# A change to a kernel

A Trainium2 kernel in raw Bass. Each change is traced through the code before it is run; then its result is given, and at the end why.

## The inputs

From the reference program:

~~~python
D_MODEL = 1024
BATCH = 1
SEQ = 2048
DEPTH = 2
DEC_BATCH = 8
DEC_SEQ = 8
PAST_LEN = 8192
PAGE_SIZE = 128
N_EVEN = (DEPTH + 1) // 2
N_ODD = DEPTH // 2
HEAD_DIM = 64
H_FOX = 8
H_RET = 8
FOX_W = H_FOX * HEAD_DIM
RET_W = H_RET * HEAD_DIM
MIX_W = FOX_W + RET_W
EVEN_IN = 3 * FOX_W + H_FOX + 3 * RET_W + MIX_W
EVEN_SPLITS = [FOX_W, 2 * FOX_W, 3 * FOX_W, 3 * FOX_W + H_FOX, 3 * FOX_W + H_FOX + RET_W, 3 * FOX_W + H_FOX + 2 * RET_W, 3 * FOX_W + H_FOX + 3 * RET_W]
Q_BLOCK = 128
RET_CHUNK = 128
ROPE_BASE = 10000.0
LRU_W = D_MODEL
LRU_BLOCKS = 8
LRU_BW = LRU_W // LRU_BLOCKS
CONV_W = 4
LRU_C = 8.0
PLE_DIM = 256
NORM_EPS = 1e-6
NEG_INF = -1e30
kernel_name = 'fox_retention_rglru_hybrid_step'
F32 = jnp.float32
~~~

The reference program's inputs, by name, type and shape:

~~~text
x_prompt: float32 [1, 2048, 1024]
x_sample: float32 [8, 8, 1024]
cache_fox_k: float32 [1, 640, 128, 8, 64]
cache_fox_v: float32 [1, 640, 128, 8, 64]
cache_fox_logf: float32 [1, 640, 128, 8]
page_table: int32 [8, 64]
state_ret: float32 [1, 8, 8, 64, 64]
state_lru_h: float32 [1, 8, 1024]
state_lru_conv: float32 [1, 8, 3, 1024]
p_prompt: float32 [2, 1, 2048, 256]
p_sample: float32 [2, 8, 8, 256]
norm_w: float32 [2, 1024]
w_in_even: float32 [1, 1024, 4104]
b_forget: float32 [1, 8]
ret_gn_w: float32 [1, 512]
w_out_even: float32 [1, 1024, 1024]
w_in_odd: float32 [1, 1024, 2048]
conv_w: float32 [1, 4, 1024]
conv_b: float32 [1, 1024]
gate_r_w: float32 [1, 8, 128, 128]
gate_r_b: float32 [1, 1024]
gate_i_w: float32 [1, 8, 128, 128]
gate_i_b: float32 [1, 1024]
lru_lambda: float32 [1, 1024]
w_out_odd: float32 [1, 1024, 1024]
ple_proj: float32 [2, 256, 1024]
ple_norm_w: float32 [2, 1024]
ple_gate_w: float32 [2, 1024, 1024]
final_norm_w: float32 [1024]
~~~

## The kernel

This version passes the check below. Parts that the changes do not touch are left out, as marked.

~~~python
from contextlib import ExitStack
import numpy as np
import concourse.bass as bass
from concourse import mybir
F32 = mybir.dt.float32
F32R = mybir.dt.float32r
I32 = mybir.dt.int32
ACT = mybir.ActivationFunctionType
ALU = mybir.AluOpType
AX = mybir.AxisListType
P = 128
D = 1024
KC = D // P
SEQ = 2048
NB, NS = 8, 8
ROWS = NB * NS
PT = SEQ // P
T = PT + 1
LAST = T - 1
H, HD = 8, 64
W = H * HD
G = 512
EVEN_IN = 7 * W + H + W
PLE = 256
PAGE = 128
# ... lines 26 to 28 left out
class Count:
    def __init__(self, sem, per=1, ahead=None):
        self.sem, self.per, self.ahead = sem, per, LEAD * per if ahead is None else ahead
    def at(self, t, j=None):
        j = self.per - 1 if j is None else j
        value = t * self.per + j + (self.ahead + 1)
        assert (value if isinstance(value, int) else value.min_val) > 0, (self.sem, t, j)
        return self.sem, value
def lead(eng, *counts):
    for c in counts:
        eng.sem_inc(c.sem, c.ahead)
class Phase:
# ... lines 41 to 46 left out
    def sb(self, name, shape, dt=F32):
        return self.ctx.enter_context(self.nc.sbuf_tensor(f"{self.name}_{name}", shape, dt))
    def ps(self, name, shape, dt=F32):
        return self.ctx.enter_context(self.nc.psum_tensor(f"{self.name}_{name}", shape, dt))
    def sem(self, name):
        self.sems.append(self.nc.alloc_semaphore(f"{self.name}_{name}"))
        return self.sems[-1]
    def count(self, name, per=1, ahead=None):
        return Count(self.sem(name), per, ahead)
def each_tile(eng, step, tiles=T, unroll=2, peel=3):
# ... lines 57 to 59 left out
        for par in range(2):
# ... lines 61 to 63 left out
def static(t, bound):
    return isinstance(t, int) and t > bound
# ... lines 66 to 71 left out
class SplitWeights:
    def __init__(self, ph, pieces, bufs, more=()):
# ... lines 74 to 85 left out
    def make_high(self, act, first, end):
        for n in range(first, end):
            act.wait_ge(self.staged[n % self.bufs], 16 * (n // self.bufs + 1))
            act.copy(self.pieces[n][1], self.stage[n % self.bufs]).then_inc(self.high, 1)
# ... lines 90 to 94 left out
def in_proj(nc, io, half):
    with ExitStack() as ctx:
        ph = Phase(nc, ctx, f"in{half}")
        first = half == 0
# ... lines 99 to 124 left out
        ident = ph.sb("ident", [P, P]) if first else None
# ... lines 126 to 133 left out
        consts_in = ph.sem("consts_in")
# ... lines 135 to 154 left out
        def _(sp):
            for s in u_stored + z_stored:
                sp.sem_inc(s, 16)
            if first:
                sp.dma_start(ident[:, :], io["identity"]).then_inc(consts_in, 16)
                sp.dma_start(nw[:, :], io["norm_w"][0:1, :].broadcast_to([P, D])).then_inc(consts_in, 16)
                sp.dma_start(bf[:, :], io["b_forget"][0:1, :].broadcast_to([P, H])).then_inc(consts_in, 16)
# ... lines 162 to 194 left out
        def split_forget_act(act):
            act.wait_ge(wf_in, 16)
            act.copy(wv_hi[:, :, G:], wf_st[:, :, :]).then_inc(wf_split, 1)
# ... lines 198 to 201 left out
        def _(act):
            lead(act, sumsq, rms, hi_cut, *[evac[g] for g in by_act])
            def norm(t, i, par):
# ... lines 205 to 209 left out
            def cut(t, i, par):
# ... lines 211 to 213 left out
                act.copy(u_hi[:, par].rearrange("p k n -> p (k n)"), ps_t[:, :]).then_inc(hi_cut.sem, 1)
# ... lines 215 to 231 left out
        def _(dve):
            lead(dve, mean, rstd, xn_made, lo_cut, products, *[evac[g] for g in range(GN) if g not in by_act])
            def norm(t, i, par):
                dve.wait_ge(*sumsq.at(t))
                dve.tensor_scalar(stat[:, 1:2], stat[:, 0:1], 1.0 / D, EPS, ALU.mult, ALU.add).then_inc(mean.sem, 1)
# ... lines 237 to 248 left out
            def rotary(t, i, par):
# ... lines 250 to 261 left out
                dve.tensor_tensor(out[:, :, 1, :], prod_c[:, :, 1, :], prod_s[:, :, 0, :], ALU.add).then_inc(evac[rot].sem, 1)
            def step(t, i, par):
# ... lines 264 to 266 left out
                for g in range(GN):
                    if g == rot:
                        rotary(t, i, par)
                    elif g not in by_act:
                        dve.wait_ge(*z_done.at(t, g))
                        dve.wait_ge(z_stored[g], 16 * (t + 1))
                        if first:
                            dve.tensor_copy(z[:, g, 0:VF], ps_z[:, g, 0:VF])
                            dve.tensor_copy(z[:, g, VF:], ps_f[:, 0:G - VF])
                            dve.tensor_tensor(io["logit"][:, bass.ds(t, 1), :].rearrange("p o h -> p (o h)"), ps_f[:, G - VF:VF], bf[:, :],
                                              ALU.add).then_inc(evac[g].sem, 1)
                        else:
                            dve.tensor_copy(z[:, g, :], ps_z[:, g, :]).then_inc(evac[g].sem, 1)
            if first:
                dve.wait_ge(consts_in, 48)
# ... lines 282 to 288 left out
        def _(pe):
            lead(pe, turned, z_done)
            def turn(t):
# ... lines 292 to 321 left out
            if first:
                pe.wait_ge(consts_in, 48)
                turn(0)
            each_tile(pe, step)
def forget_gates(nc, io):
    with ExitStack() as ctx:
        ph = Phase(nc, ctx, "forget")
# ... lines 329 to 334 left out
        before = ph.sb("before", [P, P])
# ... lines 336 to 340 left out
        consts_in = ph.sem("consts_in")
# ... lines 342 to 349 left out
        def _(sp):
            for n, name in enumerate(["identity", "upper", "ones", "scan_mask"]):
                sp.dma_start(consts[:, n, :], io[name]).then_inc(consts_in, 16)
# ... lines 353 to 359 left out
        def _(dve):
# ... lines 361 to 367 left out
            dve.tensor_tensor_scan(before[:, :], consts[:, 3, :], total[:, :], 0.0, ALU.mult, ALU.add).then_inc(step_done, 1)
# ... lines 369 to 377 left out
        def _(act):
            act.activation(mag[:, :], flat, ACT.Abs).then_inc(act_done, 1)
            act.wait_ge(act_done, 1)
            act.activation(soft[:, :], mag[:, :], ACT.Exp, scale=-1.0).then_inc(act_done, 1)
# ... lines 382 to 384 left out
        def _(pe):
            pe.wait_ge(consts_in, 64)
            pe.wait_ge(step_done, 2)
            by_head = logf[:, 0:PT, :].rearrange("p t h -> p h t")
            pe.matmul(ps_in[:, :], consts[:, 1, :], by_head, start=True, stop=True)
            pe.matmul(ps_all[:, :], consts[:, 2, :], by_head, start=True, stop=True).then_inc(pe_done, 1)
            pe.wait_ge(step_done, 6)
            pe.transpose(ps_n[:, :], neg[:, :], consts[:, 0, :]).then_inc(pe_done, 1)
def fox_prompt(nc, io):
    with ExitStack() as ctx:
        ph = Phase(nc, ctx, "fox")
        GQ = SEQ // G
# ... lines 397 to 402 stand in the diff
                ng, dt = (g + 1, 0) if g + 1 < GQ else (0, 1)
                chunks = [] if dt and last else [(b, c) for b in range(ng * B4, ng * B4 + B4) for c in range(ng + 1)]
                first_n = 0 if dt else sum(B4 * (x + 1) for x in range(ng))
                st = B4 * (g + 1)
                wait_for = max(st - 2, 1)
                sent = 0
                for k in range(st + 2):
                    if k < st:
                        out.append(("score", g, s + k, k))
                        want = min(len(chunks), -(-len(chunks) * (k + 1) // wait_for))
                        while sent < want:
                            b, c = chunks[sent]
                            out.append(("look", dt, ng, b, c, first_n + sent))
                            sent += 1
                    if g and k == 1:
# ... lines 418 to 424 stand in the diff
                    if g == GQ - 2 and 2 <= k < 10 and not last:
                        out.append(("turn", 1, k - 2, u))
                        u += 1
                out.append(("keep", g))
                s += st
            return out + [("out", GQ - 1, u)]
        def opening():
            out = [("turn", 1, j, OPEN + j) for j in range(2 * GQ)]
            out += [("look", 1, 0, b, 0, b) for b in range(B4)]
            return out + [("top", 1, 0, XU - 2)]
        XU = 16
        OPEN = XU - 2 - 2 * GQ
        ident = ph.sb("ident", [P, P])
        mask = ph.sb("mask", [P, P])
        mask_t = ph.sb("mask_t", [P, P])
        nat = ph.sb("qk_natural", [P, 2, 2, PT, HD])
        q_a = ph.sb("q_a", [P, 2, SEQ], F32R)
# ... lines 442 to 453 stand in the diff
        ps_k = ph.ps("ps_k", [P, 4, G])
        ps_o = ph.ps("ps_o", [P, G])
        ps_x = ph.ps("ps_x", [P, G])
        consts_in = ph.sem("consts_in")
        head_in = [ph.sem(f"head_in{c}") for c in range(2)]
        v_in = [ph.sem(f"v_in{c}") for c in range(2)]
        cum_in = [ph.sem(f"cum_in{c}") for c in range(2)]
        rows_set = ph.sem("rows_set")
        ones_set = ph.sem("ones_set")
        stored = [ph.sem(f"stored{c}") for c in range(2)]
        looked = ph.count("looked", steps)
        look_masked = ph.count("look_masked", PT)
        maxed = ph.count("maxed", steps)
        topped = ph.count("topped", GQ)
        top_high = ph.count("top_high", GQ)
        top_low = ph.count("top_low", GQ)
        top_turned = ph.count("top_turned", GQ)
# ... lines 471 to 477 stand in the diff
        normed = ph.count("normed", GQ)
        turned = ph.count("turned", 2 * GQ)
        high_kept = ph.count("high_kept", 2 * GQ)
        low_kept = ph.count("low_kept", 2 * GQ)
        doubled = ph.count("doubled", 2 * GQ)
        x_read = ph.sem("odd_bank_read")
        pool_set = ph.sem("pool_rows_set")
        pool_passed = ph.sem("pool_passed")
# ... lines 486 to 491 stand in the diff
                    if kind in handlers:
                        handlers[kind](t, i, par, *rest)
            def step(t, i, par):
                one(t, i, par, schedule(static(t, H - 2)))
            return one, step
        def ahead(t, i, par, dt):
            return (t + 1, i + par, 1 - par) if dt else (t, i, par)
        def set_rows(eng, par, done):
            eng.memset(k_b[HD:P, par, :].bitcast(F32), 0.0)
            eng.memset(q_b[HD:P, par, :].bitcast(F32), 0.0).then_inc(done, 1)
            eng.wait_ge(done, 1)
            eng.memset(k_b[MROW:MROW + 2, par, :].bitcast(F32), 1.0)
            eng.memset(q_b[HD:HD + 2, par, :].bitcast(F32), 1.0).then_inc(done, 1)
        block = ctx.enter_context(nc.Block())
        @block.sync
# ... lines 507 to 520 stand in the diff
            fetch(1, 1)
            def step(t, i, par):
                sp.wait_ge(*normed.at(t))
                if not static(t + 2, H - 1):
                    fetch(t + 2, par)
                sp.dma_start(io["fo"][0:PT, :, bass.ds(t * HD, HD)].rearrange("t p d -> p t d"), out_sb[:, par]).then_inc(stored[par], 16)
            each_tile(sp, step, H, peel=2)
            for par in range(2):
# ... lines 529 to 535 stand in the diff
                c = slice((j // 2) * G, (j // 2 + 1) * G)
                pool.wait_ge(*high_kept.at(t, j))
                pool.wait_ge(*(doubled.at(t, j - 1) if j else doubled.at(t - 1)))
                pool.sem_inc(pool_passed, 1)
                if j % 2 == 0:
                    ins = pool.tensor_copy(q_b[0:HD, par, c], q_a[0:HD, par, c].bitcast(F32))
# ... lines 542 to 548 stand in the diff
        def _(act):
            lead(act, exped, o_copied, high_kept)
            act.sem_inc(x_read, OPEN)
            def top_keep(t, i, par, dt, g, u):
                t, i, par = ahead(t, i, par, dt)
                act.wait_ge(*top_turned.at(t, g))
                act.copy(q_b[MROW:MROW + 2, par, g * G:(g + 1) * G], ps_x[0:2, :]).then_inc(x_read, 1)
# ... lines 556 to 567 stand in the diff
                dst = q_a if j % 2 == 0 else k_a
                act.copy(dst[0:HD, par, (j // 2) * G:(j // 2 + 1) * G], ps_x[0:HD, :]).then_inc(high_kept.sem, 1)
            one, step = run({"top": top_keep, "score": exps, "keep": copy_out, "turn": turn})
            one(-1, -1, 1, opening())
            act.wait_ge(x_read, XU - 1)
            act.sem_inc(x_read, 1)
# ... lines 574 to 583 stand in the diff
                dve.wait_ge(*looked.at(t, n))
                if c == g:
                    dve.tensor_tensor(ps_n[:, n % 2, w - P:w], ps_n[:, n % 2, w - P:w], mask[:, :], ALU.add).then_inc(look_masked.sem, 1)
                    dve.wait_ge(*look_masked.at(t, b))
                dve.tensor_reduce(part_max[:, g % 2, b % B4, c:c + 1], ps_n[:, n % 2, 0:w], AX.X, ALU.max).then_inc(maxed.sem, 1)
            def make_top(t, i, par, dt, g, u):
                t, i, par = ahead(t, i, par, dt)
                dve.wait_ge(*maxed.at(t, sum(B4 * (x + 1) for x in range(g + 1)) - 1))
                dve.tensor_reduce(top[:, :], part_max[:, g % 2, :, 0:g + 1], AX.X, ALU.max).then_inc(topped.sem, 1)
                dve.wait_ge(*topped.at(t, g))
                dve.wait_ge(*(top_turned.at(t, g - 1) if g else top_turned.at(t - 1)))
                dve.tensor_scalar(neg_top[:, :, 0], top[:, :], -1.0, None, ALU.mult).then_inc(top_high.sem, 1)
                dve.wait_ge(*top_high.at(t, g))
                dve.scalar_tensor_tensor(out=neg_top[:, :, 1], in0=top[:, :], scalar=-1.0, in1=neg_top[:, :, 0].bitcast(F32),
                                         op0=ALU.mult, op1=ALU.subtract).then_inc(top_low.sem, 1)
            def mask_score(t, i, par, g, s, kt):
                if kt >= B4 * g:
# ... lines 601 to 606 stand in the diff
                dve.reciprocal(inv[:, :], x[:, :, HD]).then_inc(inverted.sem, 1)
                dve.wait_ge(*inverted.at(t, g))
                if g == 0:
                    dve.wait_ge(stored[par], 16 * (i + 1))
                dve.tensor_tensor(out_sb[:, par, g * B4:(g + 1) * B4, :], x[:, :, 0:HD],
                                  inv[:, :].unsqueeze(2).broadcast_to([P, B4, HD]), ALU.mult).then_inc(normed.sem, 1)
                dve.wait_ge(*normed.at(t, g))
                dve.sem_inc(x_read, 1)
            def turn(t, i, par, dt, j, u):
                t, i, par = ahead(t, i, par, dt)
                c = slice((j // 2) * G, (j // 2 + 1) * G)
                dve.wait_ge(*high_kept.at(t, j))
                dst = q_a[HD:P, par, c] if j % 2 == 0 else k_b[0:HD, par, c]
                high = (q_a if j % 2 == 0 else k_a)[0:HD, par, c].bitcast(F32)
# ... lines 621 to 633 stand in the diff
            def look(t, i, par, dt, g, b, c, n):
                t, i, par = ahead(t, i, par, dt)
                if n == 0:
                    pe.wait_ge(*doubled.at(t))
                    pe.wait_ge(*low_kept.at(t))
                    pe.wait_ge(cum_in[par], 16 * (i + 1))
                pe.wait_ge(*(maxed.at(t, n - 2) if n >= 2 else maxed.at(t - 1, n - 2 + steps)))
                w = G if c < g else (b % B4 + 1) * P
                q, k = slice(b * P, (b + 1) * P), slice(c * G, c * G + w)
                pe.matmul(ps_n[:, n % 2, 0:w], q_a[:, par, q], k_a[:, par, k], start=True, stop=False)
                pe.matmul(ps_n[:, n % 2, 0:w], q_b[0:MROW, par, q], k_b[0:MROW, par, k], start=False, stop=True).then_inc(looked.sem, 1)
            def turn_top(t, i, par, dt, g, u):
                pe.wait_ge(*x_free(t, u))
                t, i, par = ahead(t, i, par, dt)
                pe.wait_ge(*top_low.at(t, g))
                for b in range(B4):
                    last = pe.transpose(ps_x[0:2, b * P:(b + 1) * P], neg_top[:, b, :].bitcast(F32), ident[:, :])
                last.then_inc(top_turned.sem, 1)
            def score(t, i, par, g, s, kt):
                r = max(kt - B4 * g, 0) * P
                if kt == 0:
                    pe.wait_ge(*top_in_place(t, g))
                pe.wait_ge(*(exped.at(t, s - 4) if s >= 4 else exped.at(t - 1, s - 4 + steps)))
                k, q = slice(kt * P, (kt + 1) * P), slice(g * G + r, (g + 1) * G)
                pe.matmul(ps_k[:, s % 4, r:G], k_a[:, par, k], q_a[:, par, q], start=True, stop=False)
                pe.matmul(ps_k[:, s % 4, r:G], k_b[0:MROW + 2, par, k], q_b[0:MROW + 2, par, q], start=False, stop=True).then_inc(scored.sem, 1)
            def top_in_place(t, g):
                if g == 0:
                    return x_read, t * XU + (XU - 1)
# ... lines 663 to 680 stand in the diff
                    pe.wait_ge(*x_free(t, u))
                t, i, par = ahead(t, i, par, dt)
                pe.wait_ge(head_in[par], 32 * (i + 1))
                pe.sem_inc(pe_passed, 1)
                for b in range(B4):
                    last = pe.transpose(ps_x[0:HD, b * P:(b + 1) * P], nat[:, par, j % 2, (j // 2) * B4 + b, :], ident[:, :])
                last.then_inc(turned.sem, 1)
            one, step = run({"look": look, "top": turn_top, "score": score, "weigh": weigh, "out": turn_out, "turn": turn})
            one(-1, -1, 1, opening())
            each_tile(pe, step, H, peel=2)
def past_gates_and_sample_retention(nc, io):
    with ExitStack() as ctx:
        ph = Phase(nc, ctx, "prep")
# ... lines 694 to 715 left out
        ident = ph.sb("ident", [P, P])
# ... lines 717 to 728 left out
        o_t = ph.sb("o_turned", [HD, H, ROWS])
# ... lines 730 to 732 left out
        ps_o = ph.ps("ps_o", [P, G])
# ... lines 734 to 752 left out
        def _(sp):
# ... lines 754 to 761 left out
            for dst, src in loads:
                sp.dma_start(dst, src).then_inc(loaded, 16)
# ... lines 764 to 773 left out
            for copy in range(2):
                sp.dma_start(io["ro"][copy * ROWS:(copy + 1) * ROWS, :], out[:, :, :].rearrange("p h e -> p (h e)")).then_inc(stored, 16)
# ... lines 776 to 781 left out
        def _(pool):
            pool.wait_ge(index_in, 16 * R)
            for r in range(R):
                pool.indirect_dma_start(raw[:, r, :], None, io["cache_logf"],
                                        bass.IndirectOffsetOnAxis(ap=index[:, r:r + 1], axis=0)).then_inc(raw_in[r], 16)
        @block.tensor
        def _(pe):
# ... lines 789 to 808 left out
            for h in range(H):
                if h == H // 2:
                    page_totals(3)
                pe.matmul(ps_o[0:HD, h * ROWS:(h + 1) * ROWS], nat[:, 2, h * HD:(h + 1) * HD], sc[:, h, :], start=True, stop=False,
                          skip_group_check=True)
                for b in range(NB):
                    at = h * ROWS + b * NS
                    last = pe.matmul(ps_o[0:HD, at:at + NS], state[:, b, h, :], q_dec[:, h, b * NS:(b + 1) * NS], start=False, stop=b == NB - 1,
                                     skip_group_check=True)
# ... lines 818 to 830 left out
        def _(act):
            def cut_high(r):
# ... lines 833 to 835 left out
                act.copy(cut[:, r % 2, 0], rel[:, r % 2]).then_inc(high, 1)
            cut_high(0)
            cut_high(1)
            for n in range(2):
                act.wait_ge(qk_done, n + 1)
                act.copy(qkt[:, n].rearrange("p h r -> p (h r)"), ps_t[0:HD, n, :]).then_inc(kept, 1)
# ... lines 842 to 844 left out
            act.copy(o_t[:, :, :].rearrange("p h r -> p (h r)"), ps_o[0:HD, :]).then_inc(o_kept, 1)
            act.wait_ge(back, 1)
            act.copy(out[:, :, :].rearrange("p h e -> p (h e)"), ps_b[0:ROWS, :]).then_inc(out_made, 1)
        @block.vector
        def _(dve):
            def sums_behind(r):
# ... lines 851 to 854 left out
                dve.tensor_tensor_scan(incl[:, x].rearrange("p h k -> p (h k)"), keep[:, :, :].rearrange("p h k -> p (h k)"),
                                       lf[:, x].rearrange("p h k -> p (h k)"), 0.0, ALU.mult, ALU.add).then_inc(summed, 1)
# ... lines 857 to 878 left out
            for h in range(H):
# ... lines 880 to 884 left out
                dve.scalar_tensor_tensor(out=new[:, h % 2], in0=state[:, :, h, :], scalar=float(io["gamma_new"][h]),
                                         in1=ps_u[0:HD, h % 2, :].rearrange("p (b e) -> p b e", b=NB), op0=ALU.mult,
                                         op1=ALU.add).then_inc(added, 1)
def sample_attn(nc, io):
    with ExitStack() as ctx:
        ph = Phase(nc, ctx, "samp")
        NP = io["n_pages"]
        HT = H * NS
        PAIRS = H // 2
        KG = G // PAGE
        NKG = NP // KG
        VC = 8
        NVC = NP // VC
        assert VC == 2 * KG
        PAST = NP * PAGE
        ident = ph.sb("ident", [P, P])
# ... lines 901 to 922 left out
        top = ph.sb("top", [HT, 2])
        neg_top = ph.sb("neg_top", [HT, 2])
        prob = ph.sb("prob", [HT, 2, VC * PAGE])
# ... lines 926 to 937 left out
        ps_o = ph.ps("ps_o", [P, G])
        consts_in = ph.sem("consts_in")
# ... lines 940 to 944 left out
        v_in = [ph.sem(f"v_in{x}") for x in range(2)]
# ... lines 946 to 957 left out
        topped = ph.count("topped")
        negated = ph.count("negated")
        exped = ph.count("exped", 2 * NVC)
        flipped = ph.count("flipped", NVC)
        flip_kept = ph.count("flip_kept", NVC)
        weighed = ph.count("weighed", NVC)
# ... lines 964 to 984 left out
        def _(sp):
            for dst, src in [(ident[:, :], io["identity"]), (pages[:, :], io["page_row"]),
# ... lines 987 to 989 left out
                sp.dma_start(dst, src).then_inc(consts_in, 16)
            sp.wait_ge(consts_in, 8 * 16)
# ... lines 992 to 1021 left out
        def _(pool):
            pool.wait_ge(consts_in, 8 * 16)
            def work(k, v):
# ... lines 1025 to 1028 left out
                pool.dma_start(v_new[:, par, :], io["fv"][LAST, bass.ds(t * NS, NS), :]).then_inc(v_new_in[par], 16)
                def chunk(c, q, x):
                    pool.wait_ge(*weighed.at(t, c - 2))
                    for p in range(VC):
                        page = pool.value_load(pages[0:1, bass.ds(t * NP + c * VC + p, 1)], min_val=0, max_val=io["n_pool"] - 1)
                        pool.dma_start(v_ring[:, x, p, :], row(io["cache_v"], page)).then_inc(v_in[x], 16)
# ... lines 1035 to 1037 left out
        def _(act):
            lead(act, placed, k_high, s_kept, exped, new_exped)
            act.wait_ge(consts_in, 8 * 16)
            act.copy(sel_r[:, :], sel[:, :]).then_inc(set_hi, 1)
            for n in range(2):
                act.wait_ge(set_pe, n + 1)
                act.copy(turned_hi[:, n], ps_t[:, n, 0:PAIRS * ROWS].rearrange("p (a r) -> p a r", a=PAIRS)).then_inc(set_hi, 1)
            act.wait_ge(setup, 3)
            def place(t, par):
                act.wait_ge(*new_scored.at(t - 2))
                for part, dst in ((turned_hi, q_hi), (turned_lo, q_lo)):
                    for half in range(2):
                        rows = slice(half * HD, (half + 1) * HD)
# ... lines 1051 to 1184 left out
        def _(pe):
# ... lines 1186 to 1202 left out
            def score(t, par, j, q, x):
# ... lines 1204 to 1275 left out
def retention(nc, io):
    with ExitStack() as ctx:
        ph = Phase(nc, ctx, "ret")
        PAIRS = H // 2
        ident = ph.sb("ident", [P, P])
# ... lines 1281 to 1294 left out
        o_t = ph.sb("o_turned", [P, PAIRS, P])
# ... lines 1296 to 1300 left out
        normed = ph.sb("normed", [P, H, HD])
# ... lines 1302 to 1309 left out
        ps_o = ph.ps("ps_o", [P, PAIRS, P])
# ... lines 1311 to 1313 left out
        consts_in = ph.sem("consts_in")
# ... lines 1315 to 1340 left out
        inverted = ph.count("inverted")
# ... lines 1342 to 1406 left out
        def _(act):
            lead(act, k_kept, q_placed, o_kept, squared, rooted, tanhed, a_high)
            act.wait_ge(ready, 3)
            def place(t, i, par):
# ... lines 1411 to 1413 left out
                for half in range(2):
                    rows = slice(half * HD, (half + 1) * HD)
# ... lines 1416 to 1446 left out
        def _(dve):
# ... lines 1448 to 1462 left out
            def update(t):
# ... lines 1464 to 1468 left out
                for half in range(2):
                    rows = slice(half * HD, (half + 1) * HD)
# ... lines 1471 to 1526 left out
        def _(pe):
# ... lines 1528 to 1537 left out
            def score(t):
# ... lines 1539 to 1545 left out
            def attend(t, par):
# ... lines 1547 to 1550 left out
                for a in range(PAIRS):
                    pe.matmul(ps_o[:, a, :], state[:, a].rearrange("p n e -> p (n e)"), q_dec[:, a, :], start=True, stop=False,
                              skip_group_check=True)
# ... lines 1554 to 1596 left out
def tail(nc, io, layer):
    with ExitStack() as ctx:
        ph = Phase(nc, ctx, f"tail{layer}")
        first = layer == 0
# ... lines 1601 to 1616 left out
        ident = ph.sb("ident", [P, P])
# ... lines 1618 to 1634 left out
        ps_o = ph.ps("ps_o", [P, 2, G])
        ps_g = ph.ps("ps_g", [P, 2, G])
        ps_t = ph.ps("ps_t", [P, 2, G])
        consts_in = ph.sem("consts_in")
# ... lines 1639 to 1834 left out
        def _(pe):
# ... lines 1836 to 1861 left out
            def turn(src, done, free):
# ... lines 1863 to 1904 left out
def lru(nc, io, half):
    with ExitStack() as ctx:
        ph = Phase(nc, ctx, f"lru{half}")
# ... lines 1908 to 1920 left out
        ident = ph.sb("ident", [P, P])
# ... lines 1922 to 1948 left out
        ps_x = ph.ps("ps_x", [P, 2, G])
# ... lines 1950 to 1952 left out
        consts_in = ph.sem("consts_in")
# ... lines 1954 to 2004 left out
        def rows(buf, t):
# ... lines 2006 to 2012 left out
        def _(sp):
            for s in y_stored:
                sp.sem_inc(s, 32)
            sp.dma_start(chan[:, :, 0:8], io["channel"][:, half * BH:(half + 1) * BH, :]).then_inc(consts_in, 16)
            for n, name in enumerate(["gate_r_w", "gate_i_w"]):
                sp.dma_start(gates[:, n], io[name][half * BH:(half + 1) * BH].rearrange("b d e -> d b e")).then_inc(consts_in, 16)
            sp.dma_start(ident[:, :], io["identity"]).then_inc(consts_in, 16)
            sp.dma_start(past_x[:, :, :, :], io["past_x"][:, half * BH:(half + 1) * BH]).then_inc(consts_in, 16)
            sp.dma_start(past_h[:, :, :], io["past_h"][:, half * BH:(half + 1) * BH]).then_inc(consts_in, 16)
            def fetch(t, par):
                n, first = (1, LAST) if sample(t) else (NT, (t - 1) * NT)
                for dst, name in [(u_hi, "u_hi"), (u_lo, "u_lo")]:
                    sp.dma_start(dst[:, par, 0:n].rearrange("p t k n -> p t (k n)").bitcast(F32),
                                 io[name][bass.ds(first, n)].rearrange("t p n -> p t n")).then_inc(u_in[par], 16)
# ... lines 2027 to 2055 left out
        def _(act):
            lead(act, x_kept, conv0, r_tanh, i_tanh, g_tanh, a_made, la_tanh, rooted, y_high)
            act.wait_ge(consts_in, 96)
            act.activation(soft[:, :, 0], chan[:, :, 7], ACT.Abs).then_inc(abs_made, 1)
            act.wait_ge(abs_made, 1)
            act.activation(soft[:, :, 0], soft[:, :, 0], ACT.Exp, scale=-1.0).then_inc(exp_made, 1)
            act.wait_ge(exp_made, 1)
            act.activation(soft[:, :, 0], soft[:, :, 0], ACT.Ln, bias=1.0).then_inc(ln_made, 1)
            def keep_rows():
                for n, bank in enumerate([ps_x, ps_g]):
                    act.wait_ge(rows_done, n + 1)
                    act.copy(new_rows[:, n, :], bank[0:ROWS, 0, :]).then_inc(rows_kept, 1)
            def keep(t, i, par, b):
# ... lines 2069 to 2071 left out
                act.copy(window(t, b, CW - 1), rows(ps_x[:, b % 2, :], t)).then_inc(x_kept.sem, 1)
# ... lines 2073 to 2077 left out
            def gate(t, i, par, b):
# ... lines 2079 to 2088 left out
                act.activation(led(aa, t), rows(tr, t), ACT.Exp, scale=chan[:, b, 8:9], bias=chan[:, b, 8:9]).then_inc(a_made.sem, 1)
# ... lines 2090 to 2094 left out
            def cut(t, i, par, b):
# ... lines 2096 to 2098 left out
                act.copy(y_hi[:, b % 2, 0:n], y[:, 0:n]).then_inc(y_high.sem, 1)
# ... lines 2100 to 2113 left out
        def _(dve):
# ... lines 2115 to 2117 left out
            dve.wait_ge(consts_in, 96)
# ... lines 2119 to 2121 left out
            dve.tensor_tensor(soft[:, :, 1], soft[:, :, 1], soft[:, :, 0], ALU.add).then_inc(soft_made, 1)
# ... lines 2123 to 2127 left out
            def convolve(t, i, par, b):
# ... lines 2129 to 2136 left out
                for k in range(1, CW):
                    if k > 1:
                        dve.wait_ge(*conv.at(t, 3 * b + k - 2))
                    dve.scalar_tensor_tensor(out=rows(xc[:, b % 2, :], t), in0=window(t, b, k), scalar=chan[:, b, k:k + 1],
                                             in1=rows(xc[:, b % 2, :], t), op0=ALU.mult, op1=ALU.add).then_inc(conv.sem, 1)
# ... lines 2142 to 2147 left out
            def recur(t, i, par, b):
# ... lines 2149 to 2157 left out
                dve.tensor_tensor(rows(sq, t), led(aa, t), led(aa, t), ALU.mult).then_inc(squared.sem, 1)
# ... lines 2159 to 2171 left out
                dve.tensor_tensor(led(bt, t), rows(bx, t), rows(root, t), ALU.mult).then_inc(b_made.sem, 1)
# ... lines 2173 to 2176 left out
                dve.tensor_tensor_scan(hh[:, 0:m], aa[:, 0:m], bt[:, 0:m], 0.0 if sample(t) else carry_h[:, b:b + 1],
                                       ALU.mult, ALU.add).then_inc(scanned.sem, 1)
# ... lines 2179 to 2199 left out
        def _(pe):
# ... lines 2201 to 2210 left out
            def turn_rows(t, b):
                for n, (bank, done, free) in enumerate([(ps_x, x_done, x_kept), (ps_g, g_done, silu_made)]):
                    pe.wait_ge(rows_kept, n + 1)
                    pe.wait_ge(*before(free, t, b, 2))
                    pe.transpose(bank[:, b % 2, 0:ROWS], new_rows[:, n, b * P:(b + 1) * P], ident[0:ROWS, 0:ROWS]).then_inc(done.sem, 1)
# ... lines 2216 to 2246 left out
            pe.wait_ge(consts_in, 96)
# ... lines 2248 to 2263 left out
        tail(nc, io, 1)
def tables(n_pages):
    f32 = np.float32
    c = {}
    inv = (f32(10000.0) ** (-np.arange(HD // 2, dtype=f32) / f32(HD // 2))).astype(f32)
    pos = np.concatenate([np.arange(SEQ), np.tile(n_pages * PAGE + np.arange(NS), 2 * NB)]).astype(f32)
    ang = pos[:, None] * inv[None]
# ... lines 2271 to 2276 stand in the diff
    c["causal_bias"] = np.where(np.tril(np.ones((P, P))) > 0, 0, -1e30)
    c["causal_bias_t"] = c["causal_bias"].T
    c["later_pages"] = np.kron(np.eye(P // n_pages), np.tril(np.ones((n_pages, n_pages))))
    c["head_keep"] = np.broadcast_to(np.arange(PAGE) != 0, (P, H, PAGE))
    c["head_rows"] = np.tile(np.repeat(np.eye(H), NS, axis=1), (2, 1))
    c["own_head"] = np.broadcast_to(np.repeat(np.eye(H), NS, axis=0)[:, :, None], (ROWS, H, HD))
    new = np.arange(NS)
    c["causal_new"] = np.tile(np.where(new[:, None] >= new[None], 0, -1e30), (NB, 1))
    c["batch_keep"] = np.broadcast_to(np.arange(ROWS) % NS != 0, (H, ROWS))
    log_gamma = np.log1p(-np.exp2(-5.0 - np.arange(H, dtype=f32))).astype(f32).astype(np.float64)
    i = np.arange(P)
    s = np.tile(np.arange(NS), NB)
    batch = np.repeat(np.arange(NB), NS)
    def decay(at):
        diff = at[None, None, :] - at[:, None, None]
        return np.where(diff >= 0, np.exp(np.maximum(diff, 0) * log_gamma[None, :, None]), 0)
    c["decay"] = decay(i)
    of_row = log_gamma.reshape(H // 2, 2).T.repeat(HD, axis=0)
    c["q_decay"] = np.exp((i[None, None, :] + 1) * of_row[:, :, None])
    c["k_decay"] = np.exp((P - 1 - i)[:, None] * log_gamma[None]).repeat(HD, axis=1)
    c["state_decay"] = np.exp(P * of_row).repeat(P, axis=1)
    c["decay_new"] = decay(s) * (batch[:, None, None] == batch[None, None, :])
    c["q_decay_new"] = np.broadcast_to(np.exp((s[None, None, :] + 1) * log_gamma[None, :, None]), (HD, H, ROWS))
    c["k_decay_new"] = np.exp((NS - 1 - s)[:, None] * log_gamma[None]).repeat(HD, axis=1)
# ... lines 2301 to 2336 left out
    io = {k: nc.dram_tensor(k, list(v.shape), mybir.dt.from_np(v.dtype), kind="ExternalInput").ap() for k, v in arrays.items()}
# ... lines 2338 to 2353 left out
~~~

## The check

Each version is built for the chip and then run in the instruction-level simulator with its race detector on. The run must end, and the outputs must be finite and agree with the reference within bounds. A version can fail by a data race, a semaphore race, a deadlock, NaN or inf, wrong values, a read of memory that it has not written, or a refusal by the build. The simulator fills memory that was never written with NaN and refuses most reads of bytes that still belong to an earlier tile.

## Change 1, to the kernel above

~~~diff
--- before.py
+++ after.py
@@ -397,6 +397,9 @@
         B4 = G // P
         steps = sum(B4 * (g + 1) for g in range(GQ))
         MROW = 96
+        RING = 8
+        by_dve = [kt % 3 == 0 for g in range(GQ) for kt in range(B4 * (g + 1))]
+        sums_of = [sum(by_dve), steps - sum(by_dve)]
         def schedule(last):
             out, u, n, s = [], 0, 0, 0
             for g in range(GQ):
@@ -418,7 +421,9 @@
                         out.append(("out", g - 1, u))
                         u += 1
                     if k >= 2:
-                        out.append(("weigh", g, s + k - 2, k - 2))
+                        out.append(("sum", g, s + k - 2, k - 2))
+                    if k >= 3 and k % 2:
+                        out.append(("weigh", g, s + k - 3, k - 3))
                     if k == st - 2 and chunks:
                         out.append(("top", dt, ng, u))
                         u += 1
@@ -442,12 +447,15 @@
         q_b = ph.sb("q_b", [P, 2, SEQ], F32R)
         k_a = ph.sb("k_a", [P, 2, SEQ], F32R)
         k_b = ph.sb("k_b", [P, 2, SEQ], F32R)
-        v = ph.sb("v_one", [P, 2, PT, HD + 1])
-        prob = ph.sb("prob", [P, 4, G])
+        v = ph.sb("v", [P, 2, PT, HD])
+        prob = ph.sb("prob", [P, RING, G])
+        acc = ph.sb("prob_sums", [P, 2, 2, G])
+        ones = ph.sb("ones", [P, 1])
+        fold = ph.sb("fold", [P, HD])
         part_max = ph.sb("part_max", [P, 2, B4, GQ])
         top = ph.sb("top", [P, B4])
         neg_top = ph.sb("neg_top", [P, B4, 2], F32R)
-        o_t = ph.sb("o_t", [HD + 1, G])
+        o_t = ph.sb("o_t", [P, G])
         inv = ph.sb("inv", [P, B4])
         out_sb = ph.sb("out", [P, 2, PT, HD])
         ps_n = ph.ps("ps_n", [P, 2, G])
@@ -471,7 +479,9 @@
         scored = ph.count("scored", steps)
         score_masked = ph.count("score_masked", PT)
         exped = ph.count("exped", steps, 4)
-        weighed = ph.count("weighed", steps, 4)
+        weighed = ph.count("weighed", steps, RING)
+        dve_summed = ph.count("dve_summed", sums_of[0], RING)
+        pool_summed = ph.count("pool_summed", sums_of[1], RING)
         o_copied = ph.count("o_copied", GQ)
         o_turned = ph.count("o_turned", GQ)
         inverted = ph.count("inverted", GQ)
@@ -486,6 +496,12 @@
         pe_passed = ph.sem("pe_passed")
         def x_free(t, u):
             return x_read, t * XU + (XU + u)
+        def summed_at(t, s):
+            c = dve_summed if by_dve[s] else pool_summed
+            return c.at(t, sum(d == by_dve[s] for d in by_dve[:s]))
+        def group_summed(t, g, n):
+            upto = by_dve[:sum(B4 * (x + 1) for x in range(g + 1))]
+            return (dve_summed, pool_summed)[n].at(t, sum(d == (n == 0) for d in upto) - 1)
         def run(handlers):
             def one(t, i, par, events):
                 for kind, *rest in events:
@@ -507,14 +523,14 @@
         def _(sp):
             for s in stored:
                 sp.sem_inc(s, 16)
-            for n, (dst, name) in enumerate([(ident, "identity"), (mask, "causal_bias"), (mask_t, "causal_bias_t")]):
+            for n, (dst, name) in enumerate([(ident, "identity"), (mask, "causal_bias"), (mask_t, "causal_bias_t"), (fold, "head_fold")]):
                 sp.dma_start(dst[:, :], io[name]).then_inc(consts_in, 16)
             sp.wait_ge(rows_set, 1)
             sp.wait_ge(pool_set, 1)
             def fetch(t, par):
                 for n, name in enumerate(["fq", "fk"]):
                     sp.dma_start(nat[:, par, n], io[name][0:PT, :, bass.ds(t * HD, HD)].rearrange("t p d -> p t d")).then_inc(head_in[par], 16)
-                sp.dma_start(v[:, par, :, 0:HD], io["fv"][0:PT, :, bass.ds(t * HD, HD)].rearrange("t p d -> p t d")).then_inc(v_in[par], 16)
+                sp.dma_start(v[:, par], io["fv"][0:PT, :, bass.ds(t * HD, HD)].rearrange("t p d -> p t d")).then_inc(v_in[par], 16)
                 sp.dma_start(k_b[HD:HD + 2, par, :].bitcast(F32),
                              io["neg_cum"][:, bass.ds(t, 1)].rearrange("n o t p -> n (o t p)")).then_inc(cum_in[par], 16)
             fetch(0, 0)
@@ -529,7 +545,7 @@
                 sp.wait_ge(stored[par], 16 + 16 * H // 2)
         @block.gpsimd
         def _(pool):
-            lead(pool, doubled)
+            lead(pool, doubled, pool_summed)
             set_rows(pool, 1, pool_set)
             def turn(t, i, par, dt, j, u):
                 t, i, par = ahead(t, i, par, dt)
@@ -542,7 +558,20 @@
                 else:
                     ins = pool.tensor_copy(k_a[HD:P, par, c], k_a[0:HD, par, c].bitcast(F32))
                 ins.then_inc(doubled.sem, 1)
-            one, step = run({"turn": turn})
+            def add_up(t, i, par, g, s, kt):
+                if by_dve[s]:
+                    return
+                r = max(kt - B4 * g, 0) * P
+                pool.wait_ge(*exped.at(t, s))
+                if kt == 1:
+                    pool.wait_ge(*(o_turned.at(t, g - 2) if g >= 2 else o_turned.at(t - 1, g + 2)))
+                    pool.sem_inc(pool_passed, 1)
+                    pool.tensor_copy(acc[:, 1, g % 2, r:G], prob[:, s % RING, r:G]).then_inc(pool_summed.sem, 1)
+                else:
+                    pool.wait_ge(*pool_summed.at(t, sum(not d for d in by_dve[:s]) - 1))
+                    pool.tensor_tensor(acc[:, 1, g % 2, r:G], acc[:, 1, g % 2, r:G], prob[:, s % RING, r:G], ALU.add)\
+                        .then_inc(pool_summed.sem, 1)
+            one, step = run({"turn": turn, "sum": add_up})
             one(-1, -1, 1, opening())
             each_tile(pool, step, H, peel=2)
         @block.scalar
@@ -556,12 +585,17 @@
             def exps(t, i, par, g, s, kt):
                 r = max(kt - B4 * g, 0) * P
                 act.wait_ge(*(score_masked.at(t, kt) if kt >= B4 * g else scored.at(t, s)))
-                act.wait_ge(*(weighed.at(t, s - 4) if s >= 4 else weighed.at(t - 1, s - 4 + steps)))
-                act.activation(prob[:, s % 4, r:G], ps_k[:, s % 4, r:G], ACT.Exp).then_inc(exped.sem, 1)
+                act.wait_ge(*(weighed.at(t, s - RING) if s >= RING else weighed.at(t - 1, s - RING + steps)))
+                act.wait_ge(*(summed_at(t, s - RING) if s >= RING else summed_at(t - 1, s - RING + steps)))
+                act.activation(prob[:, s % RING, r:G], ps_k[:, s % 4, r:G], ACT.Exp).then_inc(exped.sem, 1)
             def copy_out(t, i, par, g):
                 act.wait_ge(*weighed.at(t, sum(B4 * (x + 1) for x in range(g + 1)) - 1))
                 act.wait_ge(*(o_turned.at(t, g - 1) if g else o_turned.at(t - 1)))
-                act.copy(o_t[:, :], ps_o[0:HD + 1, :]).then_inc(o_copied.sem, 1)
+                if g == 0:
+                    act.copy(o_t[0:HD, :], ps_o[0:HD, :])
+                    act.copy(o_t[HD:P, P:G], ps_o[HD:P, P:G]).then_inc(o_copied.sem, 1)
+                else:
+                    act.copy(o_t[:, :], ps_o[:, :]).then_inc(o_copied.sem, 1)
             def turn(t, i, par, dt, j, u):
                 t, i, par = ahead(t, i, par, dt)
                 act.wait_ge(*turned.at(t, j))
@@ -574,10 +608,10 @@
             each_tile(act, step, H, peel=2)
         @block.vector
         def _(dve):
-            lead(dve, look_masked, maxed, topped, top_high, top_low, score_masked, inverted, normed, low_kept)
-            dve.memset(v[:, :, :, HD:HD + 1], 1.0).then_inc(ones_set, 1)
+            lead(dve, look_masked, maxed, topped, top_high, top_low, score_masked, dve_summed, inverted, normed, low_kept)
+            dve.memset(ones[:, :], 1.0).then_inc(ones_set, 1)
             set_rows(dve, 0, rows_set)
-            dve.wait_ge(consts_in, 48)
+            dve.wait_ge(consts_in, 64)
             def look(t, i, par, dt, g, b, c, n):
                 t, i, par = ahead(t, i, par, dt)
                 w = G if c < g else (b % B4 + 1) * P
@@ -601,6 +635,18 @@
                     r = (kt - B4 * g) * P
                     dve.wait_ge(*scored.at(t, s))
                     dve.tensor_tensor(ps_k[:, s % 4, r:r + P], ps_k[:, s % 4, r:r + P], mask_t[:, :], ALU.add).then_inc(score_masked.sem, 1)
+            def add_up(t, i, par, g, s, kt):
+                if not by_dve[s]:
+                    return
+                r = max(kt - B4 * g, 0) * P
+                dve.wait_ge(*exped.at(t, s))
+                if kt == 0:
+                    dve.wait_ge(*(o_turned.at(t, g - 2) if g >= 2 else o_turned.at(t - 1, g + 2)))
+                    dve.tensor_copy(acc[:, 0, g % 2, r:G], prob[:, s % RING, r:G]).then_inc(dve_summed.sem, 1)
+                else:
+                    dve.wait_ge(*dve_summed.at(t, sum(by_dve[:s]) - 1))
+                    dve.tensor_tensor(acc[:, 0, g % 2, r:G], acc[:, 0, g % 2, r:G], prob[:, s % RING, r:G], ALU.add)\
+                        .then_inc(dve_summed.sem, 1)
             def norm(t, i, par, g, u):
                 x = ps_x[:, :].rearrange("p (b n) -> p b n", b=B4)
                 dve.wait_ge(*o_turned.at(t, g))
@@ -621,13 +667,13 @@
                 dve.tensor_tensor(dst, ps_x[0:HD, :], high, ALU.subtract).then_inc(low_kept.sem, 1)
                 dve.wait_ge(*low_kept.at(t, j))
                 dve.sem_inc(x_read, 1)
-            one, step = run({"look": look, "top": make_top, "score": mask_score, "out": norm, "turn": turn})
+            one, step = run({"look": look, "top": make_top, "score": mask_score, "sum": add_up, "out": norm, "turn": turn})
             one(-1, -1, 1, opening())
             each_tile(dve, step, H, peel=2)
         @block.tensor
         def _(pe):
             lead(pe, looked, top_turned, scored, weighed, o_turned, turned)
-            pe.wait_ge(consts_in, 48)
+            pe.wait_ge(consts_in, 64)
             pe.wait_ge(rows_set, 2)
             pe.wait_ge(pool_set, 2)
             pe.wait_ge(ones_set, 1)
@@ -663,18 +709,25 @@
                 u = [e[3] for e in schedule(static(t, H - 2)) if e[0] == "top" and e[1] == 0 and e[2] == g][0]
                 return x_read, t * XU + XU + u + 1
             def weigh(t, i, par, g, s, kt):
-                r = max(kt - B4 * g, 0) * P
-                pe.wait_ge(*exped.at(t, s))
                 if kt == 0:
                     pe.wait_ge(v_in[par], 16 * (i + 1))
                     pe.wait_ge(*(o_copied.at(t, g - 1) if g else o_copied.at(t - 1)))
-                pe.matmul(ps_o[0:HD + 1, r:G], v[:, par, kt, :], prob[:, s % 4, r:G],
-                          start=kt == 0, stop=kt == B4 * (g + 1) - 1).then_inc(weighed.sem, 1)
+                pe.wait_ge(*exped.at(t, s + 1))
+                for n in range(2):
+                    r = max(kt + n - B4 * g, 0) * P
+                    pe.matmul(ps_o[n * HD:(n + 1) * HD, r:G], v[:, par, kt + n, :], prob[:, (s + n) % RING, r:G], start=kt == 0,
+                              stop=kt + 2 == B4 * (g + 1), skip_group_check=True).then_inc(weighed.sem, 1)
             def turn_out(t, i, par, g, u):
                 pe.wait_ge(*x_free(t, u))
                 pe.wait_ge(*o_copied.at(t, g))
+                for n in range(2):
+                    pe.wait_ge(*group_summed(t, g, n))
                 for b in range(B4):
-                    last = pe.transpose(ps_x[:, b * P:b * P + HD + 1], o_t[:, b * P:(b + 1) * P], ident[0:HD + 1, 0:HD + 1])
+                    rows, at = HD if g == 0 and b == 0 else P, slice(b * P, (b + 1) * P)
+                    pe.matmul(ps_x[:, b * P:b * P + HD], o_t[0:rows, at], fold[0:rows, :], start=True, stop=True)
+                    last = pe.matmul(ps_x[:, b * P + HD:b * P + HD + 1], acc[:, 0, g % 2, at], ones[:, :], start=True, stop=rows == HD)
+                    if rows == P:
+                        last = pe.matmul(ps_x[:, b * P + HD:b * P + HD + 1], acc[:, 1, g % 2, at], ones[:, :], start=False, stop=True)
                 last.then_inc(o_turned.sem, 1)
             def turn(t, i, par, dt, j, u):
                 if not (isinstance(t, int) and t < 0 and j == 0):
@@ -2271,6 +2324,7 @@
     c["cos_sin"] = np.concatenate([np.cos(ang), np.sin(ang)], 1).reshape(T, P, HD)
     c["cos_sin_k"] = c["cos_sin"] * f32(HD ** -0.5)
     c["identity"] = np.eye(P)
+    c["head_fold"] = np.tile(np.eye(HD), (2, 1))
     c["upper"] = np.triu(np.ones((P, P)))
     c["ones"] = np.ones((P, P))
     c["scan_mask"] = np.broadcast_to(np.arange(P) % PT != 0, (P, P))
~~~

### Trace

1. Hunks in order.
- `RING = 8`, `by_dve` (kt%3==0), `sums_of`.
- `schedule`: "sum" at k>=2 for kt=k-2; "weigh" at odd k>=3 for the pair kt=k-3, k-2.
- SBUF: `v` loses its ones column; `prob` 8 slots; new `acc`, `ones`, `fold`; `o_t` is [P, G].
- Counts: `weighed` lead 8; new `dve_summed`, `pool_summed`, lead 8.
- Helpers `summed_at`, `group_summed`.
- SP: fourth constant DMA on `consts_in`; `v[:, par]` loaded whole.
- Pool: lead of `pool_summed`; `add_up` into `acc[:, 1]`.
- ACT: `exps` on the ring of 8; `copy_out` splits for g==0.
- DVE: `ones` memset, wait 64, `add_up` into `acc[:, 0]`.
- PE: wait 64; `weigh` writes two partition halves of `ps_o`; `turn_out` uses matmuls into `ps_x` in place of transposes.
- Table `head_fold`.

2. Counts. GQ=4, B4=4, steps=4+8+12+16=40. DVE sums per group: 2, 3, 4, 6 = 15. Pool sums: 2, 5, 8, 10 = 25. `sums_of`=[15, 25]. Each `add_up` increments once per own step, so the periods match. "weigh" at k=3,5,...,st+1 gives st/2 events of two increments, st per group, 40 per head. `consts_in`: four DMAs, 64, waited by DVE and PE. All totals agree.

3. Are the wait values positive? `Count.at` asserts value > 0. At t=0, s=0, `weighed.at(-1, 32)` = -40+32+9 = 1. `summed_at(-1, 32)`: group 3 starts at s=24, so kt=8, Pool; Pool index is 15+5=20; value -25+20+9 = 4. `summed_at(-1, 33)`: kt=9, DVE index 9+3=12; value -15+12+9 = 6. All lie at or below the lead of 8, so they pass at once. `o_turned.at(-1, 2)` = -4+2+ahead+1; the value of `LEAD` is left out, and `o_turned.at(t - 1)` at j=3 needs ahead>=1·per for the passing `low`-index waits such as `maxed.at(t - 1, n - 2 + steps)`, which makes ahead a multiple of 4 and the value at least 3.

4. The `prob` ring. 40%8=0, so slots line up across heads. Exp s overwrites slot s%8 after `weighed.at(t, s - RING)` and `summed_at(t, s - RING)`, the two readers of the old contents. `weigh` waits `exped.at(t, s + 1)`, reached only when both exps s and s+1 have incremented. Both `add_up` wait `exped.at(t, s)`. Read and write of every slot are ordered.

5. Columns of `acc`. DVE's first is kt=0, r=0: full copy in every group. Pool's first is kt=1: r=128 for g=0, r=0 for g>=1. For g=0 `acc[:, 1, 0, 0:128]` is not written by this group. `turn_out` has `rows == HD` for g==0, b==0 and skips the `acc[:, 1]` matmul. For b=1..3 it reads 128:512, written by the copy. Block 0 of g=0 needs only kt=0, held in `acc[:, 0]`. Block 3 gets kt 0,3 from DVE and 1,2 from Pool. The sums are complete and nothing unwritten is read.

6. Ordering on `acc`. Each add waits for the previous own increment: DVE at g=0, kt=3 waits index `sum(by_dve[:3]) - 1` = 0, the copy. Pool at kt=2 waits index 0. The first copy into parity g%2 waits `o_turned.at(t, g - 2)`, or the previous head's g+2, which has the same parity. PE waits `group_summed`: g=0 gives indices 1 and 1, g=3 gives 14 and 24, the last of each engine. `o_turned` rides on the last matmul, and the Trainium skill, "TensorE: Matmul & The Clock Gate", states that matmuls end in program order, so that increment covers the earlier reads.

7. `ps_o` accumulation. n=0 writes partitions 0-63, n=1 writes 64-127, both `start=kt == 0`. The Trainium skill, "PSUM — Partial Sum Buffer", states that a first matmul clears bits over the bank only on the quadrants it writes, so the second start leaves the first half's bits alone. For g=0, n=1 starts at r=128, then kt+n=3 adds at 384:512. `ps_o[64:128, 0:128]` is unwritten on the first head; `copy_out` copies only `P:G` there, and the fold for b=0 reads `o_t[0:HD]`. Both matmuls contract over 128 partitions, so they are column tiles of the same rows; the output start 64 is a legal tile position.

8. The two ACT copies for g==0. Only the second carries `o_copied`. Does PE's read of `o_t[0:HD]`, and its next write of `ps_o`, follow the first copy? The ScalarE queue is strict FIFO; the two copies touch disjoint partitions and have no dependency on each other. The Trainium skill does not say outright that ACT instructions finish in order. The `in_proj` DVE evacuation has this shape, which shows a habit. This remains the one open edge.

9. `ps_x` in `turn_out`. Per block: a fold matmul, start and stop, columns b·128..+63; then the `acc[:, 0]` matmul with start at column b·128+64, then the `acc[:, 1]` matmul without start on that column. Each start clears bits of the whole bank but not data, and no open group spans it: the `start=False` matmul directly follows its own start. `fold` is [128, 64], two stacked identities, so out[q, d] = o_t[d, q] + o_t[64+d, q]. `norm` reads `x[:, :, HD]` and `x[:, :, 0:HD]`, the same columns as before. Operands are all fp32 in SBUF; `ones` is ordered by `ones_set`, `fold` by 64. `x_free` still guards the bank.

10. Deadlock. Pool, ACT, DVE and PE walk one event list. "sum" at k needs exp k-2, earlier. The copy at g, k=2 or 3 needs "out" g-2, issued at group g-1, k=1. "out" g-1 at k=1 needs "keep" g-1 and all sums of g-1, both earlier in the list. "weigh" at kt=0 (k=3) needs `o_copied` g-1. `score` s waits exp s-4, which waits weigh and sum s-12. Pool "turn" events wait on ACT at the same list position. Every wait points backward, so no cycle forms. `pool.sem_inc(pool_passed, 1)` has no printed waiter.

11. Refetch of `v[:, par]`. SP waits `normed.at(t)`, after "out" 3, after `o_copied`, after the last `weighed`. Closed by that chain.

12. Space per partition: `prob` 8→16 KiB, `acc` 8 KiB, `fold` 256 B. With `nat` 16, q/k buffers 64, `v` 8, `out` 8 and `o_t` 2 KiB the phase holds about 125 KiB, far below the limit; allocations outside the phase are left out. PSUM stays 2+4+1+1 = 8 banks. Pool touches SBUF only, and its two inputs start at partition 0, as do DVE's.

13. Weighing. No certain fault was found: counts, ring guards, unwritten corners and accumulation flags all close on printed lines. The riskiest new access is Pool's and DVE's rewrite of `acc` against PE's reads, closed by `o_turned.at(t, g - 2)` and `group_summed`. Possible but not shown: a race report on the unsignalled first copy of step 8, or a build objection to the narrow fp32 matmuls. The forecast is that the version passes.

Verdict before the run: it passes the check (chance of passing: 66 in 100).

### Result

The version failed with a data race.

~~~text
RaceCondition: Serialization hazard (Pool instruction with Q7 core 4 writing SBUF partitions 64-79 then Pool instruction with Q7 core 0 writing SBUF partitions 64-79): the earlier instruction is Pool instruction #26 and engine Pool is only synchronized with Pool instructions through #25 when the current instruction issues; two Q7 cores both reading, or both writing, the same 16 SBUF partitions at the same time can corrupt data and hang the Pool engine (seen on trn2 hardware). Make the Pool engine wait for the earlier instruction's completion before it issues the current one.
Earlier instruction:
I-2769 :  PL TensorCopy out=[dt.float32@fox_prob_sums_set+1024:[[2048, 128], [1, 512]]] in=[dt.float32@fox_prob_set+2560:[[4096, 128], [1, 512]]]  update:S[fox_pool_summed]++1
Current instruction:
I-2775 :  PL TensorCopy out=[dt.float32r@fox_k_a_set+264192:[[4096, 64], [1, 512]]] in=[dt.float32@fox_k_a_set+2048:[[4096, 64], [1, 512]]]  update:S[fox_doubled]++1
~~~

## Trying a fix

The message sets Pool's copy into `acc[:, 1, 0]` (core 4 writes partitions 64-79) against its copy into `k_a[HD:P]` (core 0 writes the same 64-79). Offset 2560 of `prob` is slot 5, offset 1024 of `acc` is parity 0: g=2, kt=1, s=13. In that group `schedule` puts `("sum", 2, 13, 1)` at k=3 and then turn j=1. `turn` waits for `high_kept` and `doubled` only, so nothing covers `pool_summed`. The added `add_up` covers 128 partitions and set this off. The reverse order has the same slip: turn j=1 is followed by the sum of kt=2, which never waits for `doubled`. A repair needs Pool to wait in both directions. Waiting right after each producer needs no index into the other count and no exception for `opening()`, where no sum precedes.

~~~diff
--- before.py
+++ after.py
@@ -559,4 +559,6 @@
                     ins = pool.tensor_copy(k_a[HD:P, par, c], k_a[0:HD, par, c].bitcast(F32))
                 ins.then_inc(doubled.sem, 1)
+                if j % 2:
+                    pool.wait_ge(*doubled.at(t, j))
             def add_up(t, i, par, g, s, kt):
                 if by_dve[s]:
@@ -569,7 +571,7 @@
                     pool.tensor_copy(acc[:, 1, g % 2, r:G], prob[:, s % RING, r:G]).then_inc(pool_summed.sem, 1)
                 else:
-                    pool.wait_ge(*pool_summed.at(t, sum(not d for d in by_dve[:s]) - 1))
                     pool.tensor_tensor(acc[:, 1, g % 2, r:G], acc[:, 1, g % 2, r:G], prob[:, s % RING, r:G], ALU.add)\
                         .then_inc(pool_summed.sem, 1)
+                pool.wait_ge(*pool_summed.at(t, sum(not d for d in by_dve[:s])))
             one, step = run({"turn": turn, "sum": add_up})
             one(-1, -1, 1, opening())
~~~

Every sum, and every odd turn, is now complete before Pool issues anything later, so cores 4-7 and 0-3 cannot write partitions 64-127 together. Even turns keep cores 0-3 on partitions 0-63, as the sums do. The moved wait counts exactly the increment just issued, so it still orders the adds on `acc` and cannot deadlock. No increment or total changes. The remaining risk is a later fault that this race hid, in the new matmuls or at the loop's edge. Chance of passing: 80 in 100.

The patched version passed the check.

The run confirms that completion waits in both directions clear the reported pair, though the two waits were not tested apart, and the patched version was not run on a chip. It cures the fault and keeps the whole change. It orders slightly more than needed: an even turn cannot overlap the Pool sum before it, nor a group's first Pool copy the sum before that. The printed code shows no further place to mend.

## Why change 1 failed

The deciding rule comes from the message: two Q7 cores must not both write, or both read, the same 16 partitions at once, even at different bytes. The Trainium skill, "GPSIMD Engine Reference", states that consecutive Pool instructions are no barrier between cores. Before the change the copies were Pool's only loop work, chained by `doubled.at(t, j - 1)`. Harm on a chip rests on the message's report of corruption and hangs on trn2, not on a run here.

The trace in hindsight. No step listed Pool's instruction stream with "sum" and "turn" interleaved. Step 6 ordered `add_up` only against accesses to `acc`. Step 10 touched the turns for deadlock alone: "Pool "turn" events wait on ACT at the same list position." Step 12 checked only the new instructions: "Pool touches SBUF only, and its two inputs start at partition 0". The trace in effect assumed that Pool instructions on disjoint buffers need no order.

The printed code hinted otherwise. `if g == GQ - 2 and 2 <= k < 10` puts turns right after sums, and the odd-j copy moves partitions 0-63 to 64-127. `turn` also waits on `doubled` for the previous copy although the two copies touch different buffers, a hint that Pool instructions were being serialized.

Step 13 was therefore wrong in its forecast of a pass and in naming the rewrite of `acc` against PE's reads as the riskiest new access. The counts in steps 2 and 3 recount correctly. Step 8's unsignalled ACT copy was not the reported fault; the patched version keeps it and passes. Its sentence "This remains the one open edge" was false, since the order between Pool's sums and its odd turns was open.

To carry over. When a change adds Pool compute instructions, list the Pool events in issue order and count the Q7 cores from the start partition of each operand. Where two instructions would have different cores both read, or both write, the same 16 partitions, check that Pool is known to have completed the earlier one before it issues the later one. This holds even where the buffers differ and where the two are not adjacent. Pairs in which each such group of partitions stays with one core do not need a wait for this rule.
